# A change to a kernel

A Trainium2 kernel in Tile. Each change is traced through the code before it is run; then its result is given, and at the end why.

## The inputs

From the reference program:

~~~python
D_MODEL = 1024
BATCH = 1
SEQ = 1024
DEPTH = 1
CHUNK = 64
D_MIX = D_MODEL
N_GROUPS = 4
GW = D_MIX // N_GROUPS
HEAD_DIM = 64
N_HEADS_GROUP = GW // HEAD_DIM
ATTN_LEFT_CHUNKS = 8
N_BAND = ATTN_LEFT_CHUNKS + 1
REL_CLIP = 256
ATTN_SCALE = HEAD_DIM ** -0.5
NEG_INF = -1e30
RWKV_W_RANK = 32
RWKV_A_RANK = 32
RWKV_G_RANK = 64
RWKV_GN_EPS = HEAD_DIM * 1e-5
LRU_CONV = 4
LRU_C = 8.0
LRU_BLOCKS = N_HEADS_GROUP
LRU_BLOCK_DIM = GW // LRU_BLOCKS
ATTN_COLS = 3 * GW
HGRN_COLS = 4 * GW
RWKV_COLS = 3 * GW + RWKV_W_RANK + RWKV_A_RANK + RWKV_G_RANK
LRU_COLS = 2 * GW
D_IN = ATTN_COLS + HGRN_COLS + RWKV_COLS + LRU_COLS
MLP_HIDDEN = 4 * D_MODEL
RMS_EPS = 1e-6
kernel_name = 'hybrid_chunk_causal_block'
~~~

The reference program's inputs, by name, type and shape:

~~~text
x: float32 [1, 1024, 1024]
norm_mix_pre: float32 [1, 1024]
norm_mix_post: float32 [1, 1024]
norm_mlp_pre: float32 [1, 1024]
norm_mlp_post: float32 [1, 1024]
w_in: float32 [1, 1024, 3200]
w_out: float32 [1, 1024, 1024]
attn_rel_bias: float32 [1, 4, 513]
hgrn_lb_logits: float32 [1, 256]
hgrn_norm: float32 [1, 256]
rwkv_mu: float32 [1, 896]
rwkv_w0: float32 [1, 256]
rwkv_w2: float32 [1, 32, 256]
rwkv_a0: float32 [1, 256]
rwkv_a2: float32 [1, 32, 256]
rwkv_g2: float32 [1, 64, 256]
rwkv_k_k: float32 [1, 256]
rwkv_k_a: float32 [1, 256]
rwkv_r_k: float32 [1, 4, 64]
rwkv_ln_w: float32 [1, 256]
rwkv_ln_b: float32 [1, 256]
lru_conv_w: float32 [1, 4, 256]
lru_conv_b: float32 [1, 256]
lru_wa: float32 [1, 4, 64, 64]
lru_ba: float32 [1, 256]
lru_wx: float32 [1, 4, 64, 64]
lru_bx: float32 [1, 256]
lru_lambda: float32 [1, 256]
mlp_w1: float32 [1, 1024, 4096]
mlp_w2: float32 [1, 4096, 1024]
~~~

## The kernel

This version passes the check below. Parts that the changes do not touch are left out, as marked.

~~~python
import math
from contextlib import ExitStack
import concourse.bass as bass
import concourse.tile as tile
from concourse import mybir
from concourse._compat import with_exitstack
F32 = mybir.dt.float32
F32R = mybir.dt.float32r
BF16 = mybir.dt.bfloat16
I32 = mybir.dt.int32
AF = mybir.ActivationFunctionType
ALU = mybir.AluOpType
AX = mybir.AxisListType
MULT, ADD, SUB, MAX, MIN = ALU.mult, ALU.add, ALU.subtract, ALU.max, ALU.min
PSUM = bass.MemoryType.PSUM
DRAM = bass.MemoryType.DRAM
P = 128
D = 1024
SEQ = 1024
# ... lines 20 to 32 stand in the diff
for _name, _w in (("g_pre", 8), ("g_mlp", 8), ("mu", 7), ("w0", 2), ("a0", 2), ("k_k", 2), ("k_a", 2),
                  ("cw", 8), ("cb", 2), ("ba", 2), ("bx", 2), ("lam", 2)):
    VEC[_name] = _n
    _n += _w
NVEC = _n
W_LO, W_K, W_R, W_V = 2560, 2048, 1792, 2304
H_Q, H_F, H_I, H_G = 768, 1024, 1280, 1536
A_Q, A_K, A_V = 0, 256, 512
L_X, L_G = 2688, 2944
# ... lines 42 to 50 left out
def body(ctx: ExitStack, tc: tile.TileContext, A: dict, out: bass.AP, dbg=None, stop_after=None):
    nc = tc.nc
    V, S, G, T = nc.vector, nc.scalar, nc.gpsimd, nc.tensor
    const = ctx.enter_context(tc.tile_pool(name="const", bufs=1))
    dram = ctx.enter_context(tc.tile_pool(name="dram", bufs=1, space=DRAM))
    small = ctx.enter_context(tc.tile_pool(name="small", bufs=2))
    uid = [0]
    def nm(base):
        uid[0] += 1
        return f"{base}_{uid[0]}"
    def bank(name, tag="pa"):
        return psp.tile([P, 512], F32, tag=tag, name=nm(name), bufs=PB[tag])
    def load(name, shape, pool=const):
# ... lines 64 to 71 stand in the diff
    G.memset(bcol[:, 0:1], RMS_EPS)
# ... lines 73 to 78 stand in the diff
        return vecs[:, c:c + 1]
    consts = {}
    def load_consts():
        for name, shape in (("cmask", [P, 512]), ("masks", [P, 2 * P]), ("bones", [P, 2]), ("rkw", [P, 4]),
                            ("lo2", [P, 256]), ("lnw", [P, 256]), ("lnb", [P, 256]), ("hnorm", [P, 256]),
                            ("lgate", [P, 512])):
            consts[name] = load(name, shape, keep)
        lm = ub("lm")[:, 0:6 * CH]
        nc.sync.dma_start(lm, A["lmask"])
        lm8 = keep.tile([P, 6 * CH], mybir.dt.uint8, tag="lm8", name="lm8")
        V.tensor_copy(lm8[:], lm)
        consts["lmask"] = lm8
# ... lines 91 to 123 stand in the diff
        return mx.tile([P, 512], dt, tag="uc", name=nm(name), bufs=NC)
    def ud(name, dt=F32):
        return mx.tile([P, 512], dt, tag="ud", name=nm(name), bufs=ND)
    def ud3(name, w, dt=F32):
        return mx.tile([P, 512 // w, w], dt, tag="ud", name=nm(name), bufs=ND)
    def ub3(name, w, dt=F32):
# ... lines 130 to 135 stand in the diff
    hlast = [keep.tile([P, 1], F32, name=f"hlast{j}") for j in range(2)]
    kk = [keep.tile([P, SEQ], F32, name=f"kk{j}") for j in range(2)]
    vv = keep.tile([P, NK, 256], F32, name="vv")
    sp8 = keep.tile([P, 4], F32, name="sp8")
    zqs = [keep.tile([P, 4, 2, CH], F32, name=f"zq{i}") for i in range(2)]
    rs1 = keep.tile([P, 4], F32, name="rs1")
    hS = [keep.tile([P, CH], F32, name=f"hS{j}") for j in range(2)]
    wsrc = {}
    off = 0
    for c, w in win_groups():
        wsrc[c] = [A["win"][off + i] for i in range(w // P)]
        off += w // P
    x1d = dram.tile([SEQ, D], F32, name="x1d")
    mixd = [dram.tile([NK, P, TH], F32, name=f"mixd{i}") for i in range(2)]
    def norm_split(hf, xs, rb):
        hs = []
# ... lines 152 to 154 left out
            hi = hp.tile([P, TH], F32R, tag="hh", name=nm("hh"))
            lo = hp.tile([P, TH], F32R, tag="hl", name=nm("hl"), bufs=10)
# ... lines 157 to 160 left out
        h = hp.tile([P, TH], F32, tag="hl", name=nm("xT"), bufs=10)
        nc.sync.dma_start(h[:], A["xT"][:, k, hf * TH:(hf + 1) * TH])
        return h
    def inv_rms(pss, rs):
        S.activation(rs[:], pss, AF.Sqrt, bias=B_EPS, scale=1.0 / D)
        V.reciprocal(rs[:], rs[:])
    def spread(rs):
        rb = bank("rb", "fm")
        for t in range(4):
            dg = small.tile([P, P], F32, tag="pdg", name=nm("pdg"))
            V.tensor_scalar(dg[:], ident[:], rs[:, t:t + 1], None, MULT)
# ... lines 172 to 191 stand in the diff
        ss = small.tile([P, 4], F32, tag="prs", name=nm("prs"))
        for t in range(4):
            xt = wpool[0].tile([P, 1024], F32, tag="wr", name=nm("xsq"), bufs=2)
            nc.sync.dma_start(xt[:], A["x"][TH + t * P:TH + (t + 1) * P, :])
            S.activation(xt[:], xt[:], AF.Square, accum_out=ss[:, t:t + 1])
        inv_rms(ss[:], rs1)
    def prep1():
        xs = {k: xload(1, k) for k in range(2)}
        def get(k):
            h = xs[k]
            if k > 0 and k + 1 < NK:
                xs[k + 1] = xload(1, k + 1)
# ... lines 204 to 210 stand in the diff
            ks = slice(k * P, (k + 1) * P)
            T.matmul(ps[:], wh[:, ks], hi[:], start=(k == 0), stop=False)
            T.matmul(ps[:], wh[:, ks], lo[:], start=False, stop=False)
            T.matmul(ps[:], wl[:, ks], hi[:], start=False, stop=(k == NK - 1))
        return ps
    def proj_tm(hs, col):
        pss = [bank("tm", "fm") for _ in range(2)]
        for i, src in enumerate(wsrc[col]):
# ... lines 219 to 237 left out
        om = consts["om"]
        tmp = u("shtmp")
        S.activation(tmp[:], ps[:], AF.Identity, scale=om[:, j:j + 1])
        xs = u(name)
# ... lines 242 to 249 left out
        om = consts["om"]
# ... lines 251 to 257 left out
        al, be, kt, rt, vt = [], [], [], [], []
# ... lines 259 to 385 left out
        p1 = bank("p1")
# ... lines 387 to 391 left out
        T1 = u3("T1", 32)
# ... lines 393 to 395 left out
        p2 = bank("p2")
# ... lines 397 to 405 left out
        st = small.tile([P, 16, 6], F32, tag="st", name=nm("st"), bufs=1)
# ... lines 407 to 518 left out
    def to_mix(y, hf, f0, tile2k, ptag):
        for j in range(2):
            pm = bank("pm", ptag)
            for t in range(4):
                T.transpose(pm[:, t * P:(t + 1) * P], y[t // 2][:, t % 2, j * P:(j + 1) * P], ident[:])
            m = tile2k("mx")
            S.copy(m[:], pm[:])
            nc.sync.dma_start(mixd[hf][f0 + j], m[:])
# ... lines 527 to 547 stand in the diff
        for j in range(2):
            pq = proj_fm(hs, H_Q + j * P)
            q2 = ub("q2")
            S.activation(q2[:], pq[:], AF.Tanh, scale=0.5)
            V.scalar_tensor_tensor(q2[:], q2[:], 1.0, pq[:], ADD, MULT)
# ... lines 553 to 555 left out
        pi = proj_tm(hs, H_I)
# ... lines 557 to 559 left out
        pg = proj_tm(hs, H_G)
# ... lines 561 to 566 left out
        for j in range(2):
            key, cum, q2 = fq[j]
            G.tensor_tensor(gg[j][:], gg[j][:],
                            consts["hnorm"][:, j * P:(j + 1) * P].unsqueeze(1).to_broadcast([P, 4, P]), MULT)
            att = [ub3("att", P) for _ in range(2)]
# ... lines 572 to 589 stand in the diff
                for p in range(2):
                    r = slice(64 * p, 64 * p + 64)
                    up = lambda t: t[r].rearrange("p (t b two h) -> p t b two h", t=4, two=2, h=h)[:, :, :, 1, :]
                    V.tensor_tensor(zq[r, :, p, :].rearrange("p t (b h) -> p t b h", h=h), up(z), up(q2), MULT)
                pz = bank("pz", "ph")
                for t in range(4):
                    T.matmul(pz[:, t * P:(t + 1) * P], z[:, t * P:(t + 1) * P], zq[:, t, :, :].rearrange("p a b -> p (a b)"), start=True, stop=True)
                for p in range(2):
                    V.copy_predicated(att[p][:].rearrange("p t (b two h) -> p t b two h", two=2, h=h)[:, :, :, 1, :],
                                      lmask[:, li * CH:(li + 1) * CH].rearrange("p (b h) -> p b h", h=h).unsqueeze(1)
# ... lines 600 to 606 stand in the diff
            dots = small.tile([P, 4, 2], F32, tag="dots", name=nm("dots"))
            S.copy(dots[:], pdt[:, 0:8].rearrange("p (t h) -> p t h", h=2))
            qe = ub("qe")
            S.activation(qe[:], cum[:], AF.Exp)
            lamz = small.tile([P, 8], F32, tag="lamz", name=nm("lamz"))
            qe3, c38 = c3(qe[:]), c3(cum[:])
            S.copy(lamz[:], qe3[:, :, CH - 1])
            V.tensor_tensor(qe[:], qe[:], q2[:], MULT)
# ... lines 615 to 621 stand in the diff
            ket = ub3("ket", P)
            S.copy(ket[:], pke[:].rearrange("p (t f) -> p t f", f=P))
            sall = ub3("sall", CH)
            for cc in range(2):
                pin = bank("pin", "ph")
# ... lines 627 to 688 left out
            bias = mx.tile([P, 640], F32, tag="bias", name=nm("bias"), bufs=1)
# ... lines 690 to 711 left out
                pt = mx.tile([P, 5, P], F32, tag="pt", name=nm("pt"), bufs=2)
# ... lines 713 to 730 left out
    def lru_setup():
# ... lines 732 to 739 left out
        V.memset(w[2][:], 1.0 / 17)
        for n in (15, 13, 11, 9, 7, 5, 3, 1):
            V.tensor_tensor(w[2][:], w[2][:], w[1][:], MULT)
# ... lines 743 to 758 stand in the diff
                if hf:
# ... lines 760 to 824 stand in the diff
                        hi, lo = mhl[k]
                        tsl = slice(t * P, (t + 1) * P)
                        cs = slice(c * 512, (c + 1) * 512)
                        T.matmul(pss[t][:], hi[:, tsl], wh[:, cs], start=(k == 0), stop=False)
                        T.matmul(pss[t][:], hi[:, tsl], wl[:, cs], start=False, stop=False)
# ... lines 830 to 1008 stand in the diff
            load_consts()
            lru_setup()
# ... lines 1011 to 1028 stand in the diff
    f = {k: np.asarray(v) for k, v in inputs.items()}
    a = {}
    x = f["x"][0]
    a["x"] = x
    a["xT"] = x.T.reshape(NK, P, SEQ).transpose(1, 0, 2)
    w_in = f["w_in"][0]
    tiles = []
# ... lines 1036 to 1042 left out
    cw = f["lru_conv_w"][0]
# ... lines 1044 to 1052 left out
    same = s_ // CH == t_ // CH
# ... lines 1054 to 1079 left out
    a["lgate"] = g.reshape(P, 512)
    rel = np.clip(np.arange(640)[None, :] - 512 - np.arange(P)[:, None], -256, 256) + 256
    ab = f["attn_rel_bias"][0][:, rel]
    ab[:, :CH, 576:] = -1e30
    ab[:, CH:, :CH] = -1e30
# ... lines 1085 to 1091 stand in the diff
    import concourse.bacc as bacc
    from concourse.bass_utils import run_bass_kernel_spmd
    a = pack(inputs)
# ... lines 1095 to 1102 left out
~~~

## The check

Each version is built for the chip and then run in the instruction-level simulator with its race detector on. The run must end, and the outputs must be finite and agree with the reference within bounds. A version can fail by a data race, a semaphore race, a deadlock, NaN or inf, wrong values, a read of memory that it has not written, or a refusal by the build. The simulator fills memory that was never written with NaN and refuses most reads of bytes that still belong to an earlier tile. Tile gives a tile its slot at its first write; tiles of one tag take their slots in the order in which the code first writes them, while other ready work may be reordered; a deadlock over slots is found when the kernel is built.

## Change 1, to the kernel above

~~~diff
--- before.py
+++ after.py
@@ -20,13 +20,19 @@
 TH = 512
 NK = 8
 NHID = 32
-NA, NB, NC, ND = 18, 13, 7, 5
+NA, NB, NC, ND = 18, 11, 5, 5
 PB = {"fm": 2, "pa": 2, "py": 1, "pb": 2, "ph": 1}
 CH = 64
 RMS_EPS = 1e-6
 GN_EPS = 64 * 1e-5
+GELU_C = math.sqrt(2.0 / math.pi)
 DECAY_C = math.exp(-0.5)
-ORDER = ("ALH", "HAL")
+PRIO_UP = 400
+NFILL = 3
+NWR, NHL, NHO, NS1, NHL2, NY = 4, 6, 4, 4, 3, 4
+GROUPS = (1, 3, 4, 4, 4)
+ORDER = ("RALH", "RHAL")
+PRIO = {"p1": 700, "R0": 0, "A0": 0, "L0": 0, "H0": 0, "R1": 200, "A1": 0, "L1": 200, "H1": 0}
 LEVELS = (32, 16, 8, 4, 2, 1)
 VEC = {}
 _n = 0
@@ -64,8 +70,8 @@
         t = pool.tile(shape, F32, tag=name, name=name)
         nc.sync.dma_start(t[:], A[name])
         return t
-    vecs = load("vecs", [P, NVEC])
-    ident = load("ident", [P, P])
+    vecs = const.tile([P, NVEC], F32, tag="vecs", name="vecs")
+    ident = const.tile([P, P], F32, tag="ident", name="ident")
     ones = const.tile([P, P], F32, tag="ones", name="ones")
     G.memset(ones[:], 1.0)
     bcol = const.tile([P, 4], F32, tag="bcol", name="bcol")
@@ -73,6 +79,8 @@
     G.memset(bcol[:, 1:2], -math.log(2.0))
     G.memset(bcol[:, 2:3], 4.0 * RMS_EPS)
     G.memset(bcol[:, 3:4], GN_EPS)
+    warm = const.tile([P, 1], F32, tag="warm", name="warm")
+    S.activation(warm[:], bcol[:, 0:1], AF.Sqrt)
     B_EPS, B_LN, B_4EPS, B_GN = (bcol[:, i:i + 1] for i in range(4))
     def vec(name, i=0):
         c = VEC[name] + i
@@ -91,33 +99,35 @@
         om = keep.tile([P, 25], F32, tag="om", name="om")
         V.tensor_scalar(om[:, 0:7], vecs[:, VEC["mu"]:VEC["mu"] + 7], -1.0, 1.0, MULT, ADD)
         V.tensor_scalar(om[:, 9:11], vecs[:, VEC["k_k"]:VEC["k_k"] + 2], -1.0, None, MULT)
-        V.tensor_scalar(om[:, 11:13], vecs[:, VEC["ba"]:VEC["ba"] + 2], -1.0, None, MULT)
         for i, name in ((13, "bx"), (15, "k_k"), (17, "k_a"), (21, "w0"), (23, "a0")):
             V.tensor_scalar(om[:, i:i + 2], vecs[:, VEC[name]:VEC[name] + 2], 0.5, None, MULT)
         V.tensor_scalar(om[:, 19:21], om[:, 17:19], -1.0, 1.0, MULT, ADD)
         consts["om"] = om
-    def wload(src):
+    def wload(src, eng=None):
         wp = wpool[0]
         raw = wp.tile([P, 1024], F32, tag="wr", name=nm("wr"), bufs=2)
         nc.sync.dma_start(raw[:], src)
         hi = wp.tile([P, 1024], F32R, tag="wh", name=nm("wh"))
         S.copy(hi[:], raw[:])
         lo = wp.tile([P, 1024], F32R, tag="wl", name=nm("wl"))
-        G.tensor_tensor(lo[:], raw[:], hi[:].bitcast(F32), SUB)
+        (eng or G).tensor_tensor(lo[:], raw[:], hi[:].bitcast(F32), SUB)
         return hi, lo
     def split(eng_lo, hi, lo, src, scale=None):
         S.copy(hi, src)
         eng_lo.tensor_tensor(lo, src, hi.bitcast(F32), SUB)
     part1 = ctx.enter_context(ExitStack())
     wpool = [part1.enter_context(tc.tile_pool(name="wp", bufs=2))]
-    psp = part1.enter_context(tc.tile_pool(name="psp", bufs=1, space=PSUM))
+    psp_ = ctx.enter_context(ExitStack())
+    psp = psp_.enter_context(tc.tile_pool(name="psp", bufs=1, space=PSUM))
     hp = part1.enter_context(tc.tile_pool(name="hp", bufs=8))
-    keep = part1.enter_context(tc.tile_pool(name="keep", bufs=1))
-    mx = part1.enter_context(tc.tile_pool(name="mx", bufs=2))
+    ma = part1.enter_context(tc.tile_pool(name="ma", bufs=2))
+    right = ctx.enter_context(ExitStack())
+    keep = right.enter_context(tc.tile_pool(name="keep", bufs=1, side="right"))
+    mx = right.enter_context(tc.tile_pool(name="mx", bufs=2, side="right"))
     def u(name, dt=F32):
-        return mx.tile([P, 512], dt, tag="ua", name=nm(name), bufs=NA)
+        return ma.tile([P, 512], dt, tag="ua", name=nm(name), bufs=NA)
     def u3(name, w, dt=F32):
-        return mx.tile([P, 512 // w, w], dt, tag="ua", name=nm(name), bufs=NA)
+        return ma.tile([P, 512 // w, w], dt, tag="ua", name=nm(name), bufs=NA)
     def ub(name, dt=F32):
         return mx.tile([P, 512], dt, tag="ub", name=nm(name), bufs=NB)
     def uc(name, dt=F32):
@@ -130,6 +140,7 @@
         return mx.tile([P, 512 // w, w], dt, tag="ub", name=nm(name), bufs=NB)
     def w4(name, shape):
         return mx.tile(shape, F32, tag="w4", name=nm(name), bufs=2)
+    early = {}
     lastc = keep.tile([P, 7], F32, name="lastc")
     cum_dummy = None
     x3c = [keep.tile([P, 3], F32, name=f"x3c{j}") for j in range(2)]
@@ -172,20 +183,24 @@
             T.matmul(rb[:, t * P:(t + 1) * P], ones[:], dg[:], start=True, stop=True)
         return rb
     def prep0():
-        xs = []
-        sq = [u("sqa") for _ in range(2)]
+        xs, sqs = [], []
         for k in range(NK):
             h = xload(0, k)
             xs.append(h)
-            if k == 0:
-                S.activation(sq[0][:], h[:], AF.Square)
-            else:
-                S.activation(sq[1][:], h[:], AF.Square)
-                V.tensor_tensor(sq[0][:], sq[0][:], sq[1][:], ADD)
+            sq = u("sqa")
+            S.activation(sq[:], h[:], AF.Square)
+            sqs.append(sq)
+            if k == 3:
+                nc.sync.dma_start(vecs[:], A["vecs"])
+                nc.sync.dma_start(ident[:], A["ident"])
+            if k:
+                V.tensor_tensor(sqs[0][:], sqs[0][:], sq[:], ADD)
+        for c in (W_LO, W_K):
+            early[c] = wload(wsrc[c][0])
         pss = bank("pst", "fm")
         rs = small.tile([P, 4], F32, tag="prs", name=nm("prs"))
         for t in range(4):
-            T.matmul(pss[:, t:t + 1], sq[0][:, t * P:(t + 1) * P], ones[:, 0:1], start=True, stop=True)
+            T.matmul(pss[:, t:t + 1], sqs[0][:, t * P:(t + 1) * P], ones[:, 0:1], start=True, stop=True)
         inv_rms(pss[:, 0:4], rs)
         return norm_split(0, lambda k: xs[k], spread(rs))
     def stats1():
@@ -204,7 +219,7 @@
             return h
         return norm_split(1, get, spread(rs1))
     def proj_fm(hs, col):
-        wh, wl = wload(wsrc[col][0])
+        wh, wl = early.pop(col) if col in early else wload(wsrc[col][0])
         ps = bank("fm", "fm")
         for k in range(NK):
             hi, lo = hs[k]
@@ -527,21 +542,19 @@
     def hgrn(hf, hs):
         lmask = consts["lmask"][:]
         fq, pfs = [], []
+        kp = mx.tile([P, 2, 512], F32, tag="kp", name=nm("kp"), bufs=1)
         for j in range(2):
             pf = proj_fm(hs, H_F + j * P)
-            ab = ub("fabs")
-            S.activation(ab[:], pf[:], AF.Abs)
-            S.activation(ab[:], ab[:], AF.Exp, scale=-1.0)
-            pfs.append((pf, ab))
-        for pf, ab in pfs:
-            S.activation(ab[:], ab[:], AF.Ln, bias=1.0)
+            S.activation(kp[:, j, :], pf[:], AF.Abs)
+            S.activation(kp[:, j, :], kp[:, j, :], AF.Exp, scale=-1.0)
+            pfs.append(pf)
+        S.activation(kp[:], kp[:], AF.Ln, bias=1.0)
         for j in range(2):
-            pf, ab = pfs[j]
+            pf, key = pfs[j], kp[:, j, :]
             lf = ub("lf")
-            V.scalar_tensor_tensor(lf[:], pf[:], 0.0, ab[:], MIN, SUB)
-            key = ab
-            V.tensor_tensor(key[:], lf[:], pf[:], SUB)
-            S.activation(key[:], key[:], AF.Exp, bias=B_LN)
+            V.scalar_tensor_tensor(lf[:], pf[:], 0.0, key, MIN, SUB)
+            V.tensor_tensor(key, lf[:], pf[:], SUB)
+            S.activation(key, key, AF.Exp, bias=B_LN)
             cum = ub("cum")
             V.tensor_tensor_scan(cum[:], consts["cmask"][:], lf[:], 0.0, MULT, ADD)
             fq.append((key, cum))
@@ -572,18 +585,18 @@
             for p in range(2):
                 G.memset(att[p][:], 0.0)
             for li, h in enumerate(LEVELS):
-                v4 = lambda t: t[:].rearrange("p (b two h) -> p b two h", two=2, h=h)
+                v4 = lambda t: t.rearrange("p (b two h) -> p b two h", two=2, h=h)
                 z = ub("z")
-                z4 = v4(z)
+                z4 = v4(z[:])
                 if h > 1:
-                    c4 = v4(cum)
+                    c4 = v4(cum[:])
                     ref = c4[:, :, 0, h - 1:h].to_broadcast([P, TH // (2 * h), h])
                     G.tensor_tensor(z4[:, :, 1, :], c4[:, :, 1, :], ref, SUB)
                     G.tensor_tensor(z4[:, :, 0, :], ref, c4[:, :, 0, :], SUB)
                     S.activation(z[:], z[:], AF.Exp)
                     V.tensor_tensor(z4[:, :, 0, :], z4[:, :, 0, :], v4(key)[:, :, 0, :], MULT)
                 else:
-                    G.tensor_tensor(z4[:, :, 1, :], v4(cum)[:, :, 1, :], v4(cum)[:, :, 0, :], SUB)
+                    G.tensor_tensor(z4[:, :, 1, :], v4(cum[:])[:, :, 1, :], v4(cum[:])[:, :, 0, :], SUB)
                     S.activation(z4[:, :, 1, :], z4[:, :, 1, :], AF.Exp)
                     G.tensor_copy(z4[:, :, 0, :], v4(key)[:, :, 0, :])
                 zq = zqs[li % 2]
@@ -600,7 +613,7 @@
                                       .to_broadcast([P, 4, CH // h, h]),
                                       pz[:].rearrange("p (t c b h) -> p t c b h", t=4, c=2, h=h)[:, :, p])
             dq = ub("dq")
-            G.tensor_tensor(dq[:], q2[:], key[:], MULT)
+            G.tensor_tensor(dq[:], q2[:], key, MULT)
             pdt = bank("pdt", "ph")
             for t in range(4):
                 T.matmul(pdt[:, 2 * t:2 * t + 2], dq[:, t * P:(t + 1) * P], consts["bones"][:], start=True, stop=True)
@@ -615,7 +628,7 @@
             ke = ub("ke")
             G.tensor_tensor(c3(ke[:]), c38[:, :, CH - 1:CH].to_broadcast([P, 8, CH]), c38, SUB)
             S.activation(ke[:], ke[:], AF.Exp)
-            V.tensor_tensor(ke[:], ke[:], key[:], MULT)
+            V.tensor_tensor(ke[:], ke[:], key, MULT)
             pke = bank("pke", "ph")
             for t in range(4):
                 T.transpose(pke[:, t * P:(t + 1) * P], ke[:, t * P:(t + 1) * P], ident[:])
@@ -743,16 +756,17 @@
             V.tensor_scalar(w[2][:], w[2][:], 1.0 / n, None, ADD)
         V.tensor_tensor(w[2][:], w[2][:], w[0][:], MULT)
         V.tensor_scalar(w[3][:], lam, -1.0, 0.0, MULT, MAX)
-        V.tensor_scalar(w[2][:], w[2][:], 16.0, None, MULT)
-        V.scalar_tensor_tensor(sp8[:, 0:2], w[3][:], 8.0, w[2][:], MULT, ADD)
+        V.tensor_scalar(w[2][:], w[2][:], 8.0, None, MULT)
+        V.scalar_tensor_tensor(sp8[:, 0:2], w[3][:], 4.0, w[2][:], MULT, ADD)
         V.tensor_scalar(sp8[:, 2:4], sp8[:, 0:2], -1.0, None, MULT)
     def lru(hf, hs):
         om = consts["om"]
         st = []
+        cvp = mx.tile([P, 2, TH], F32, tag="cvp", name=nm("cvp"), bufs=1)
         for j in range(2):
             px = proj_fm(hs, L_X + j * P)
-            cv = uc("cv")
-            S.activation(cv[:], px[:], AF.Identity, scale=vec("cw", 6 + j), bias=vec("cb", j))
+            cv = cvp[:, j, :]
+            S.activation(cv, px[:], AF.Identity, scale=vec("cw", 6 + j), bias=vec("cb", j))
             for i in (2, 1, 0):
                 sh = 3 - i
                 V.scalar_tensor_tensor(cv[:, sh:], px[:, 0:TH - sh], vec("cw", 2 * i + j), cv[:, sh:], MULT, ADD)
@@ -760,65 +774,71 @@
                     V.scalar_tensor_tensor(cv[:, 0:sh], x3c[j][:, i:3], vec("cw", 2 * i + j), cv[:, 0:sh], MULT, ADD)
             if hf == 0:
                 V.tensor_copy(x3c[j][:], px[:, TH - 3:TH])
-            gates = []
+            pgs = []
             for i in range(2):
                 pg = bank("plg", "ph")
-                T.matmul(pg[:], consts["lgate"][:, (2 * i + j) * P:(2 * i + j + 1) * P], cv[:], start=True, stop=True)
+                T.matmul(pg[:], consts["lgate"][:, (2 * i + j) * P:(2 * i + j + 1) * P], cv, start=True, stop=True)
                 g = uc("lg")
                 if i == 0:
-                    S.activation(g[:], pg[:], AF.Exp, scale=-1.0, bias=om[:, 11 + j:12 + j])
-                    V.tensor_scalar(g[:], g[:], 1.0, None, ADD)
-                    V.reciprocal(g[:], g[:])
+                    e = uc("le")
+                    V.tensor_scalar(e[:], pg[:], vec("ba", j), 0.0, ADD, MIN)
+                    S.activation(e[:], e[:], AF.Exp)
+                    S.activation(g[:], pg[:], AF.Abs, bias=vec("ba", j))
+                    S.activation(g[:], g[:], AF.Tanh, scale=0.5)
+                    V.scalar_tensor_tensor(g[:], g[:], 1.0, e[:], ADD, MULT)
                 else:
                     S.activation(g[:], pg[:], AF.Tanh, scale=0.5, bias=om[:, 13 + j:14 + j])
-                gates.append(g)
-            gr, gi = gates
+                pgs.append(g)
+            gr, gi = pgs
+            V.scalar_tensor_tensor(gi[:], gi[:], 1.0, cv, ADD, MULT)
             th = uc("lth")
             S.activation(th[:], gr[:], AF.Tanh, scale=sp8[:, j:j + 1])
             a = gr
             S.activation(a[:], gr[:], AF.Exp, scale=sp8[:, 2 + j:3 + j])
-            V.scalar_tensor_tensor(gi[:], gi[:], 1.0, cv[:], ADD, MULT)
-            sq = cv
-            S.activation(sq[:], a[:], AF.Square)
-            V.scalar_tensor_tensor(sq[:], sq[:], 1.0, th[:], ADD, MULT)
-            st.append((a, gi, sq))
-        for a, gi, sq in st:
-            S.activation(sq[:], sq[:], AF.Sqrt, scale=0.25)
+            S.activation(cv, a[:], AF.Square)
+            V.scalar_tensor_tensor(cv, cv, 1.0, th[:], ADD, MULT)
+            st.append((a, gi, cv))
+        S.activation(cvp[:], cvp[:], AF.Sqrt, scale=0.25)
         for j in range(2):
             a, gi, sq = st[j]
-            V.tensor_tensor(gi[:], gi[:], sq[:], MULT)
-            hh = sq
-            V.tensor_tensor_scan(hh[:], a[:], gi[:], 0.0 if hf == 0 else hlast[j][:], MULT, ADD)
+            V.tensor_tensor(gi[:], gi[:], sq, MULT)
+            V.tensor_tensor_scan(sq, a[:], gi[:], 0.0 if hf == 0 else hlast[j][:], MULT, ADD)
             if hf == 0:
-                G.tensor_copy(hlast[j][:], hh[:, TH - 1:TH])
-        pgs = [proj_fm(hs, L_G + j * P) for j in range(2)]
+                G.tensor_copy(hlast[j][:], sq[:, TH - 1:TH])
         for j in range(2):
-            S.activation(st[j][1][:], pgs[j][:], AF.Gelu_apprx_tanh)
-        for j in range(2):
-            ge, hh = st[j][1], st[j][2]
-            V.tensor_tensor(hh[:], hh[:], ge[:], MULT)
+            pg = proj_fm(hs, L_G + j * P)
+            a, w, hh = st[j]
+            S.activation(w[:], pg[:], AF.Square)
+            V.tensor_scalar(w[:], w[:], GELU_C * 0.044715, GELU_C, MULT, ADD)
+            V.tensor_tensor(w[:], w[:], pg[:], MULT)
+            S.activation(w[:], w[:], AF.Tanh)
+            V.scalar_tensor_tensor(w[:], w[:], 1.0, pg[:], ADD, MULT)
+            V.scalar_tensor_tensor(hh, hh, 0.5, w[:], MULT, MULT)
             if dbg:
-                dbg(f"yd{hf}{j}", hh)
-            nc.sync.dma_start(mixd[hf][6 + j], hh[:])
-    def out0():
-        gm = [u("gpost1") for _ in range(2)]
-        for n in range(2):
-            nc.sync.dma_start(gm[n][:], A["gpost"][:, n * 512:(n + 1) * 512])
-        ss = small.tile([P, 4, 2], F32, tag="oss0", name="oss0", bufs=1)
-        rs = small.tile([P, 4], F32, tag="ors0", name="ors0", bufs=1)
+                dbg(f"yd{hf}{j}", cvp[:, j:j + 1, :])
+            nc.sync.dma_start(mixd[hf][6 + j], hh)
+    gm = []
+    def out_load(hf):
         mhl = []
         for k in range(NK):
             m = hp.tile([P, TH], F32, tag="hl", name=nm("mraw"), bufs=10)
-            nc.sync.dma_start(m[:], mixd[0][k])
+            nc.sync.dma_start(m[:], mixd[hf][k])
             hi = hp.tile([P, TH], F32R, tag="hh", name=nm("mh"))
             lo = hp.tile([P, TH], F32R, tag="hl", name=nm("ml"), bufs=10)
             split(V, hi[:], lo[:], m[:])
             mhl.append((hi, lo))
+        return mhl
+    def out_mm(hf, mhl):
+        if hf == 0:
+            for n in range(2):
+                gm.append(u("gpost"))
+                nc.sync.dma_start(gm[n][:], A["gpost"][:, n * 512:(n + 1) * 512])
+        ss = small.tile([P, 4, 2], F32, tag="oss", name=nm("oss"))
         ys = {}
         for n in range(2):
             pss = [bank("po", "fm" if t < 2 else "pa") for t in range(4)]
             for k2 in range(4):
-                wh, wl = wload(A["wout"][n, k2])
+                wh, wl = wload(A["wout"][n, k2], V if hf else G)
                 for t in range(4):
                     for c in range(2):
                         k = 2 * k2 + c
@@ -830,179 +850,303 @@
                         T.matmul(pss[t][:], lo[:, tsl], wh[:, cs], start=False, stop=(k == NK - 1))
             for t in range(4):
                 y = u("yo")
-                V.tensor_copy(y[:], pss[t][:])
-                junk = u("junk")
-                S.activation(junk[:], pss[t][:], AF.Square, accum_out=ss[:, t, n:n + 1])
-                ys[t, n] = y
+                S.activation(y[:], pss[t][:], AF.Square, accum_out=ss[:, t, n:n + 1])
+                if n == 0:
+                    V.tensor_copy(y[:], pss[t][:])
+                ys[t, n] = (y, y if n == 0 else pss[t])
+        return ys, ss
+    def residual(hf, ys, ss):
+        rs = small.tile([P, 4], F32, tag="ors", name=nm("ors"))
+        V.tensor_tensor(rs[:], ss[:, :, 0], ss[:, :, 1], ADD)
+        inv_rms(rs[:], rs)
+        s2 = small.tile([P, 4, 2], F32, tag="oss", name=nm("oss"))
         for t in range(4):
-            V.tensor_tensor(rs[:, t:t + 1], ss[:, t, 0:1], ss[:, t, 1:2], ADD)
-        inv_rms(rs[:], rs)
+            r = slice(hf * TH + t * P, hf * TH + (t + 1) * P)
+            for n in (1, 0):
+                ns = slice(n * 512, (n + 1) * 512)
+                y, src = ys[t, n]
+                xt = u("xres")
+                nc.sync.dma_start(xt[:], A["x"][r, ns])
+                V.scalar_tensor_tensor(y[:], src[:], rs[:, t:t + 1], gm[n][:], MULT, MULT)
+                (V if n else G).tensor_tensor(y[:], y[:], xt[:], ADD)
+                nc.sync.dma_start(x1d[r, ns], y[:])
+                S.activation(xt[:], y[:], AF.Square, accum_out=s2[:, t, n:n + 1])
+        r2 = small.tile([P, 4], F32, tag="mrs", name=nm("mrs"))
+        V.tensor_tensor(r2[:], s2[:, :, 0], s2[:, :, 1], ADD)
+        inv_rms(r2[:], r2)
         for t in range(4):
             for n in range(2):
+                y = ys[t, n][0]
+                if n:
+                    V.tensor_scalar(y[:], y[:], r2[:, t:t + 1], None, MULT)
+                else:
+                    S.mul(y[:], y[:], r2[:, t:t + 1])
+    def part2():
+        right.close()
+        pw1 = ctx.enter_context(tc.tile_pool(name="pw1", bufs=1, side="right", reuse_waits="tile"))
+        ctx2 = ctx.enter_context(ExitStack())
+        pb0 = ctx2.enter_context(tc.tile_pool(name="pb0", bufs=1, side="right", reuse_waits="tile"))
+        raw0_ = ctx2.enter_context(ExitStack())
+        praw0 = raw0_.enter_context(tc.tile_pool(name="praw0", bufs=1, side="right", reuse_waits="tile"))
+        raw0 = [praw0.tile([P, TH], F32, name=f"raw0{k}") for k in range(NK)]
+        B1 = [(pb0.tile([P, TH], F32R, name=f"b1h{k}"), pb0.tile([P, TH], F32R, name=f"b1l{k}")) for k in range(NK)]
+        def raw(name):
+            return pw1.tile([P, 1024], F32, tag="wr", name=nm(name), bufs=NWR)
+        nhl = [0]
+        hl2 = []
+        def hl(name):
+            nhl[0] += 1
+            if hl2 and nhl[0] % (NHL + NHL2) >= NHL:
+                t = hl2[0].tile([P, 2, 512], F32R, tag="hl2", name=nm(name), bufs=NHL2)
+            else:
+                t = pw1.tile([P, 2, 512], F32R, tag="hl", name=nm(name), bufs=NHL)
+            return t
+        def parts(src, name, eng):
+            t = hl(name)
+            S.copy(t[:, 0, :], src)
+            eng.tensor_tensor(t[:, 1, :], src, t[:, 0, :].bitcast(F32), SUB)
+            return t[:, 0, :], t[:, 1, :]
+        hd = [dram.tile([2, P, SEQ], F32, name=f"hd{p}") for p in range(NHID // 2)]
+        def mm1(ps, w, b, start, stop):
+            wh, wl = w
+            for k in range(4):
+                ks = slice(k * P, (k + 1) * P)
+                bh, bl = b[k]
+                T.matmul(ps[:], wh[:, ks], bh[:], start=(start and k == 0), stop=False, skip_group_check=True)
+                T.matmul(ps[:], wh[:, ks], bl[:], start=False, stop=False, skip_group_check=True)
+                T.matmul(ps[:], wl[:, ks], bh[:], start=False, stop=(stop and k == 3), skip_group_check=True)
+        def relu2(dst, src):
+            S.activation(dst, src, AF.Relu)
+            S.activation(dst, dst, AF.Square)
+        def ho(name):
+            return pw1.tile([P, 512], F32, tag="ho", name=nm(name), bufs=NHO)
+        def put(p, i, j, h):
+            nc.sync.dma_start(hd[p][i, :, j * 512:(j + 1) * 512], h[:])
+        def up_first(p):
+            r0 = raw("w1")
+            nc.sync.dma_start(r0[:], A["w1"][2 * p])
+            w = [parts(r0[:, i * 512:(i + 1) * 512], "w11", G) for i in range(2)]
+            a = bankm("pa_")
+            mm1(a, w[0], B1[0:4], True, True)
+            s1 = pw1.tile([P, 512], F32, tag="s1", name=nm("s1"), bufs=NS1)
+            S.copy(s1[:], a[:])
+            return r0, a, s1, w[1]
+        def up_c11(p, a, w):
+            mm1(a, w, B1[4:8], False, True)
+            h = ho("ho")
+            S.activation(h[:], a[:], AF.Relu)
+            V.scalar_tensor_tensor(h[:], a[:], 0.0, h[:], MAX, MULT)
+            put(p, 0, 0, h)
+        def up_rest(p, r0, a, s1, w12, Bt):
+            B22, T1, T2, T3, T4 = Bt
+            r1 = raw("w1")
+            nc.sync.dma_start(r1[:], A["w1"][2 * p + 1])
+            A11, A12, A21, A22 = r0[:, 0:512], r0[:, 512:], r1[:, 0:512], r1[:, 512:]
+            sa = psc.tile([P, 512], F32, tag="sa", name=nm("sa"), bufs=2)
+            G.tensor_tensor(sa[:], A21, A22, ADD)
+            c = bankm("pc_")
+            mm1(c, parts(sa[:], "s1", G), T1, True, True)
+            s5 = psc.tile([P, 512], F32, tag="s5", name=nm("s5"), bufs=2)
+            S.copy(s5[:], c[:])
+            V.tensor_tensor(sa[:], sa[:], A11, SUB)
+            b = bankm("pb_")
+            mm1(b, parts(sa[:], "s2", G), T2, True, True)
+            s6 = psc.tile([P, 512], F32, tag="s6", name=nm("s6"), bufs=2)
+            V.tensor_tensor(s6[:], s1[:], b[:], ADD)
+            V.tensor_tensor(A21, A11, A21, SUB)
+            d = bankm("pd_")
+            mm1(d, parts(A21, "s3", G), T3, True, True)
+            V.tensor_tensor(s5[:], s5[:], d[:], ADD)
+            if p >= NFILL:
+                up_c11(p, a, w12)
+            V.tensor_tensor(A12, A12, sa[:], SUB)
+            mm1(c, parts(A12, "s4", V), B22, False, True)
+            h = ho("ho")
+            V.tensor_tensor(h[:], s6[:], c[:], ADD)
+            relu2(h[:], h[:])
+            put(p, 0, 1, h)
+            mm1(d, parts(A22, "w22", V), T4, False, True)
+            for j, z in enumerate((d, s5)):
+                h = ho("ho")
+                V.tensor_tensor(h[:], s6[:], z[:], ADD)
+                relu2(h[:], h[:])
+                put(p, 1, j, h)
+        y0, ss0 = out_mm(0, out_load(0))
+        m1 = out_load(1)
+        residual(0, y0, ss0)
+        def h2t(ys, k, newbank):
+            ps = newbank("h2")
+            for t in range(4):
+                T.transpose(ps[:, t * P:(t + 1) * P], ys[t, k // 4][0][:, (k % 4) * P:(k % 4 + 1) * P], ident[:])
+            return ps
+        for k in range(NK):
+            ps = h2t(y0, k, lambda n: bank(n, "pb"))
+            S.mul(raw0[k][:], ps[:], vec("g_mlp", k))
+            S.copy(B1[k][0][:], raw0[k][:])
+            V.scalar_tensor_tensor(B1[k][1][:], ps[:], vec("g_mlp", k), B1[k][0][:].bitcast(F32), MULT, SUB)
+        y1, ss1 = out_mm(1, m1)
+        residual(1, y1, ss1)
+        psp_.close()
+        ps2 = ctx.enter_context(tc.tile_pool(name="ps2", bufs=1, space=PSUM, reuse_waits="tile"))
+        def bankm(name):
+            return ps2.tile([P, 512], F32, tag="m", name=nm(name), bufs=8)
+        fst = []
+        def fill(p):
+            fst.append(up_first(p))
+            up_c11(p, fst[p][1], fst[p][3])
+        with tc.high_priority(offset=PRIO_UP):
+            for p in range(NFILL):
+                fill(p)
+        part1.close()
+        pb1_ = ctx2.enter_context(ExitStack())
+        pb1 = pb1_.enter_context(tc.tile_pool(name="pb1", bufs=1, reuse_waits="tile"))
+        raw1_ = pb1_.enter_context(ExitStack())
+        praw1 = raw1_.enter_context(tc.tile_pool(name="praw1", bufs=1, reuse_waits="tile"))
+        raw1 = [praw1.tile([P, TH], F32, name=f"raw1{k}") for k in range(NK)]
+        Bt = [[(pb1.tile([P, TH], F32R, name=f"bt{i}h{k}"), pb1.tile([P, TH], F32R, name=f"bt{i}l{k}"))
+               for k in range(4)] for i in range(5)]
+        def bsplit(i, k, src, eng):
+            split(eng, Bt[i][k][0][:], Bt[i][k][1][:], src)
+        for k in range(4):
+            g0, g1 = vec("g_mlp", k), vec("g_mlp", k + 4)
+            b12, b22 = raw1[k][:], raw1[k + 4][:]
+            b11, b21 = raw0[k][:], raw0[k + 4][:]
+            pt = h2t(y1, k, bankm)
+            S.mul(b12, pt[:], g0)
+            V.scalar_tensor_tensor(b11, pt[:], g0, b11, MULT, SUB)
+            bsplit(1, k, b11, V)
+            pt = h2t(y1, k + 4, bankm)
+            S.mul(b22, pt[:], g1)
+            V.scalar_tensor_tensor(b11, pt[:], g1, b11, MULT, SUB)
+            bsplit(2, k, b11, G)
+        for k in range(4):
+            b12, b22 = raw1[k][:], raw1[k + 4][:]
+            b11, b21 = raw0[k][:], raw0[k + 4][:]
+            G.tensor_tensor(b12, b22, b12, SUB)
+            bsplit(3, k, b12, V)
+            bsplit(0, k, b22, G)
+            V.tensor_tensor(b11, b21, b11, SUB)
+            bsplit(4, k, b11, V)
+        raw1_.close()
+        raw0_.close()
+        psc = pb1_.enter_context(tc.tile_pool(name="psc", bufs=1, reuse_waits="tile"))
+        for p in range(NHID // 2):
+            if p < NFILL:
+                up_rest(p, *fst[p], Bt)
+            else:
+                up_rest(p, *up_first(p), Bt)
+        ctx2.close()
+        p2 = ctx.enter_context(tc.tile_pool(name="p2", bufs=1, reuse_waits="tile"))
+        hl2.append(p2)
+        acc = [[p2.tile([P, 512], F32, name=f"acc{i}{t}") for t in range(4)] for i in range(7)]
+        nraw = [0]
+        def raw2(name):
+            i = nraw[0] // 4 % (NY + 1)
+            nraw[0] += 1
+            if i == 0:
+                return raw(name)
+            return p2.tile([P, 1024], F32, tag="wr2", name=nm(name), bufs=4 * NY)
+        def tsum(name):
+            return p2.tile([P, 512], F32, tag="ts", name=nm(name), bufs=8)
+        def group(g, ps_, last):
+            ab = []
+            for p in ps_:
+                a0, a1, b0, b1 = (raw2(n) for n in ("ha", "ha", "wb", "wb"))
+                nc.sync.dma_start(a0[:], hd[p][0])
+                nc.sync.dma_start(a1[:], hd[p][1])
+                nc.sync.dma_start(b0[:], A["w2"][2 * p])
+                nc.sync.dma_start(b1[:], A["w2"][2 * p + 1])
+                lo, hi = slice(0, 512), slice(512, 1024)
+                ab.append(dict(A11=a0[:, lo], A21=a0[:, hi], A12=a1[:, lo], A22=a1[:, hi],
+                               B11=b0[:, lo], B12=b0[:, hi], B21=b1[:, lo], B22=b1[:, hi]))
+            def tt(eng, q, o, x, y, op):
+                if o not in q:
+                    q[o] = tsum(o)[:]
+                eng.tensor_tensor(q[o], q[x], q[y], op)
+            order = (0, 1, 4, 5, 2, 6, 3) if last else (0, 4, 5, 6, 1, 2, 3)
+            for i in order:
+                banks = [bankm("q") for _ in range(4)]
+                for n, (p, q) in enumerate(zip(ps_, ab)):
+                    if i == 4:
+                        tt(V, q, "S", "A21", "A22", ADD)
+                        tt(V, q, "T", "B12", "B11", SUB)
+                    elif i == 5:
+                        tt(V, q, "S", "S", "A11", SUB)
+                        tt(V, q, "T", "B22", "T", SUB)
+                    elif i == 6:
+                        tt(V, q, "A21", "A11", "A21", SUB)
+                        tt(V, q, "B12", "B22", "B12", SUB)
+                    elif i == 2:
+                        tt(V, q, "S", "A12", "S", SUB)
+                    elif i == 3:
+                        tt(V, q, "T", "B21", "T", SUB)
+                    x, y = (("A11", "B11"), ("A12", "B21"), ("S", "B22"), ("A22", "T"), ("S", "T"), ("S", "T"),
+                            ("A21", "B12"))[i]
+                    ah, al = parts(q[x], "a2", G)
+                    bh, bl = parts(q[y], "b2", ENGB[i])
+                    for t in range(4):
+                        tsl = slice(t * P, (t + 1) * P)
+                        o = banks[t][:]
+                        T.matmul(o, ah[:, tsl], bh, start=(n == 0), stop=False, skip_group_check=True)
+                        T.matmul(o, ah[:, tsl], bl, start=False, stop=False, skip_group_check=True)
+                        T.matmul(o, al[:, tsl], bh, start=False, stop=(n == len(ps_) - 1), skip_group_check=True)
+                for t in range(4):
+                    if g == 0:
+                        S.copy(acc[i][t][:], banks[t][:])
+                    else:
+                        V.tensor_tensor(acc[i][t][:], acc[i][t][:], banks[t][:], ADD)
+                if last:
+                    finish(i)
+        def add(t, o, x, y):
+            V.tensor_tensor(acc[o][t][:], acc[x][t][:], acc[y][t][:], ADD)
+        gmt = []
+        def finish(i):
+            if i == 0:
+                m = raw("gmlp")
+                nc.sync.dma_start(m[:], A["gmlp"])
+                gmt.append(m)
+            for t in range(4):
+                if i == 1:
+                    add(t, 1, 0, 1)
+                elif i == 4:
+                    pass
+                elif i == 5:
+                    add(t, 5, 5, 0)
+                    add(t, 0, 5, 4)
+                elif i == 2:
+                    add(t, 2, 0, 2)
+                    rows_out(t, acc[1][t], acc[2][t])
+                elif i == 6:
+                    add(t, 4, 6, 0)
+                    add(t, 5, 5, 6)
+                elif i == 3:
+                    add(t, 3, 3, 5)
+                    rows_out(4 + t, acc[3][t], acc[4][t])
+        def rows_out(t, c0, c1):
+            r = slice(t * P, (t + 1) * P)
+            gm = gmt[0]
+            ss = small.tile([P, 4], F32, tag="fss", name=nm("fss"), bufs=4)
+            xt = raw("x1r")
+            nc.sync.dma_start(xt[:], x1d[r, :])
+            for n, c in ((1, c1), (0, c0)):
                 ns = slice(n * 512, (n + 1) * 512)
-                y = ys[t, n]
-                xt = u("xres")
-                nc.sync.dma_start(xt[:], A["x"][t * P:(t + 1) * P, ns])
-                V.scalar_tensor_tensor(y[:], y[:], rs[:, t:t + 1], gm[n][:], MULT, MULT)
-                V.tensor_tensor(y[:], y[:], xt[:], ADD)
-                nc.sync.dma_start(x1d[t * P:(t + 1) * P, ns], y[:])
-    def part2():
-        p2 = ctx.enter_context(tc.tile_pool(name="p2", bufs=1, reuse_waits="tile"))
-        ps2 = ctx.enter_context(tc.tile_pool(name="ps2", bufs=8, space=PSUM, reuse_waits="tile"))
-        wpool[0] = ctx.enter_context(tc.tile_pool(name="wp2", bufs=4, reuse_waits="tile"))
-        def bank2(name):
-            return ps2.tile([P, 512], F32, tag="ps2", name=nm(name))
-        def t512(tag, name, dt=F32):
-            return p2.tile([P, 512], dt, tag=tag, name=nm(name), bufs=2)
-        def hid(tag, name, dt=F32R):
-            return p2.tile([P, SEQ], dt, tag=tag, name=nm(name), bufs=6)
-        h2 = [(p2.tile([P, SEQ], F32R, name=f"h2h{k}"), p2.tile([P, SEQ], F32R, name=f"h2l{k}")) for k in range(NK)]
-        acc = [p2.tile([P, D], F32, name=f"acc{t}") for t in range(8)]
-        gm = p2.tile([P, D], F32, tag="gm", name="gpost")
-        nc.sync.dma_start(gm[:], A["gpost"])
-        junk = p2.tile([P, D], BF16, name="junk2")
-        def rows(t):
-            return slice(t * P, (t + 1) * P)
-        sst = small.tile([P, 2, 4], F32, tag="oss", name="oss", bufs=1)
-        def proj_out(hf):
-            ss = sst
-            mhl = []
-            for k2 in range(4):
-                hi, lo = hid("hidh", "mh"), hid("hidl", "ml")
-                for kk in range(2):
-                    cs = slice(kk * 512, (kk + 1) * 512)
-                    m = t512("hsq", "mraw")
-                    nc.sync.dma_start(m[:], mixd[hf][2 * k2 + kk])
-                    split(V, hi[:, cs], lo[:, cs], m[:])
-                mhl.append((hi, lo))
-            for n in range(2):
-                ns = slice(n * 512, (n + 1) * 512)
-                pss = [bank2("po") for t in range(4)]
-                for k2 in range(4):
-                    wh, wl = wload(A["wout"][n, k2])
-                    hi, lo = mhl[k2]
-                    for t in range(4):
-                        for kk in range(2):
-                            k = 2 * k2 + kk
-                            tsl = slice(kk * 512 + t * P, kk * 512 + (t + 1) * P)
-                            cs = slice(kk * 512, (kk + 1) * 512)
-                            T.matmul(pss[t][:], hi[:, tsl], wh[:, cs], start=(k == 0), stop=False)
-                            T.matmul(pss[t][:], hi[:, tsl], wl[:, cs], start=False, stop=False)
-                            T.matmul(pss[t][:], lo[:, tsl], wh[:, cs], start=False, stop=(k == NK - 1))
-                for t in range(4):
-                    S.copy(acc[4 * hf + t][:, ns], pss[t][:])
-                    S.activation(junk[:, ns], pss[t][:], AF.Square, accum_out=ss[:, n, t:t + 1])
-        def residual(hf):
-            ss = sst
-            rs = small.tile([P, 4], F32, tag="ors", name=nm("ors"))
-            V.tensor_tensor(rs[:], ss[:, 0, :], ss[:, 1, :], ADD)
-            inv_rms(rs[:], rs)
-            for t in range(4):
-                a = acc[4 * hf + t]
-                for n in range(2):
-                    ns = slice(n * 512, (n + 1) * 512)
-                    xt = t512("rl", "xres")
-                    nc.sync.dma_start(xt[:], A["x"][rows(4 * hf + t), ns])
-                    V.scalar_tensor_tensor(a[:, ns], a[:, ns], rs[:, t:t + 1], gm[:, ns], MULT, MULT)
-                    V.tensor_tensor(a[:, ns], a[:, ns], xt[:], ADD)
-                nc.sync.dma_start(x1d[rows(4 * hf + t), :], a[:])
-        def normed(hf):
-            ss = small.tile([P, 4], F32, tag="mss", name=nm("mss"))
-            for t in range(4):
-                a = acc[4 * hf + t]
-                if hf == 0:
-                    nc.sync.dma_start(a[:], x1d[rows(t), :])
-                S.activation(junk[:], a[:], AF.Square, accum_out=ss[:, t:t + 1])
-            r2 = small.tile([P, 4], F32, tag="mrs", name=nm("mrs"))
-            inv_rms(ss[:], r2)
-            for t in range(4):
-                a = acc[4 * hf + t]
-                V.tensor_scalar(a[:], a[:], r2[:, t:t + 1], None, MULT)
-        def to_h2(hf):
-            for k in range(NK):
-                ps = bank2("h2")
-                for t in range(4):
-                    T.transpose(ps[:, t * P:(t + 1) * P], acc[4 * hf + t][:, k * P:(k + 1) * P], ident[:])
-                hi, lo = (z[:, hf * TH:(hf + 1) * TH] for z in h2[k])
-                S.mul(hi, ps[:], vec("g_mlp", k))
-                V.scalar_tensor_tensor(lo, ps[:], vec("g_mlp", k), hi.bitcast(F32), MULT, SUB)
-        NG = 4
-        NGRP = NHID // NG
-        def up(w, hh, hl, n):
-            wh, wl = w
-            cs = slice(n * 512, (n + 1) * 512)
-            ps = bank2("m1")
-            for k in range(NK):
-                ks = slice(k * P, (k + 1) * P)
-                T.matmul(ps[:], wh[:, ks], h2[k][0][:, cs], start=(k == 0), stop=False)
-                T.matmul(ps[:], wh[:, ks], h2[k][1][:, cs], start=False, stop=False)
-                T.matmul(ps[:], wl[:, ks], h2[k][0][:, cs], start=False, stop=(k == NK - 1))
-            rl = t512("rl", "rl")
-            S.activation(rl[:], ps[:], AF.Relu)
-            hs_ = t512("hsq", "hsq")
-            V.scalar_tensor_tensor(hs_[:], ps[:], 0.0, rl[:], MAX, MULT)
-            S.copy(hh[:, cs], hs_[:])
-            G.tensor_tensor(hl[:, cs], hs_[:], hh[:, cs].bitcast(F32), SUB)
-        def down(g, t, n, ws, hids):
-            cs = slice(n * 512, (n + 1) * 512)
-            tsl = rows(t)
-            ps = bank2("m2")
-            for c in range(NG):
-                wh, wl = ws[c // 2]
-                wsl = slice((c % 2) * 512, (c % 2 + 1) * 512)
-                hh, hl = hids[c]
-                T.matmul(ps[:], hh[:, tsl], wh[:, wsl], start=(c == 0), stop=False)
-                T.matmul(ps[:], hh[:, tsl], wl[:, wsl], start=False, stop=False)
-                T.matmul(ps[:], hl[:, tsl], wh[:, wsl], start=False, stop=(c == NG - 1))
-            if g == 0:
-                V.tensor_copy(acc[t][:, cs], ps[:])
-            else:
-                V.tensor_tensor(acc[t][:, cs], acc[t][:, cs], ps[:], ADD)
-        normed(0)
-        proj_out(1)
-        to_h2(0)
-        residual(1)
-        normed(1)
-        w1s = [wload(A["w1"][c]) for c in range(NG)]
-        hids = [(hid("hidh", "hidh"), hid("hidl", "hidl")) for _ in range(NG)]
-        for c in range(NG):
-            up(w1s[c], *hids[c], 0)
-        to_h2(1)
-        for c in range(NG):
-            up(w1s[c], *hids[c], 1)
-        for g in range(NGRP):
-            if g > 0:
-                hids = []
-                for c in range(NG):
-                    w = wload(A["w1"][g * NG + c])
-                    hids.append((hid("hidh", "hidh"), hid("hidl", "hidl")))
-                    for n in range(2):
-                        up(w, *hids[c], n)
-            if g < NGRP - 1:
-                for n in range(2):
-                    ws = [wload(A["w2"][g, n, k2]) for k2 in range(NG // 2)]
-                    for t in range(8):
-                        down(g, t, n, ws, hids)
-        gm = p2.tile([P, D], F32, tag="gm", name="gmlp")
-        nc.sync.dma_start(gm[:], A["gmlp"])
-        g = NGRP - 1
-        ws = [[wload(A["w2"][g, n, k2]) for k2 in range(NG // 2)] for n in range(2)]
-        for t in range(8):
-            ss = small.tile([P, 4], F32, tag="fss", name=nm("fss"), bufs=4)
-            for n in range(2):
-                ns = slice(n * 512, (n + 1) * 512)
-                down(g, t, n, ws[n], hids)
-                S.activation(junk[:, ns], acc[t][:, ns], AF.Square, accum_out=ss[:, n:n + 1])
+                junk = tsum("junk")
+                S.activation(junk[:], c[:], AF.Square, accum_out=ss[:, n:n + 1])
+                V.tensor_tensor(c[:], c[:], gm[:, ns], MULT)
             V.tensor_tensor(ss[:, 2:3], ss[:, 0:1], ss[:, 1:2], ADD)
             S.activation(ss[:, 3:4], ss[:, 2:3], AF.Sqrt, bias=B_EPS, scale=1.0 / D)
             V.reciprocal(ss[:, 3:4], ss[:, 3:4])
-            for n in range(2):
+            for n, c in ((1, c1), (0, c0)):
                 ns = slice(n * 512, (n + 1) * 512)
-                xt = t512("rl", "x1r")
-                nc.sync.dma_start(xt[:], x1d[rows(t), ns])
-                V.scalar_tensor_tensor(acc[t][:, ns], acc[t][:, ns], ss[:, 3:4], gm[:, ns], MULT, MULT)
-                V.tensor_tensor(acc[t][:, ns], acc[t][:, ns], xt[:], ADD)
-                nc.sync.dma_start(out[rows(t), ns], acc[t][:, ns])
+                V.scalar_tensor_tensor(c[:], c[:], ss[:, 3:4], xt[:, ns], MULT, ADD)
+                nc.sync.dma_start(out[r, ns], c[:])
+        ENGB = (G, G, V, V, V, G, V)
+        p = 0
+        for g, n in enumerate(GROUPS):
+            group(g, range(p, p + n), g == len(GROUPS) - 1)
+            p += n
+    def early_by(n):
+        return tc.high_priority(offset=n) if n else ExitStack()
     for hf in range(2):
         if hf == 0:
             hs = prep0()
@@ -1011,18 +1155,15 @@
             for zq in zqs:
                 G.memset(zq[:], 0.0)
         else:
-            hs = prep1()
-        rwkv(hf, hs)
-        if hf == 0:
-            stats1()
-        if stop_after == f"rwkv{hf}":
-            return
+            with early_by(PRIO["p1"]):
+                hs = prep1()
         for f in ORDER[hf]:
-            {"A": attention, "L": lru, "H": hgrn}[f](hf, hs)
+            with early_by(PRIO[f + str(hf)]):
+                {"R": rwkv, "A": attention, "L": lru, "H": hgrn}[f](hf, hs)
+            if f == "R" and hf == 0:
+                stats1()
         if stop_after == f"mix{hf}":
             return
-    out0()
-    part1.close()
     part2()
 def pack(inputs):
     import numpy as np
@@ -1085,7 +1226,7 @@
     a["abias"] = ab
     a["wout"] = f["w_out"][0].reshape(4, 2, P, 2, 512).transpose(3, 0, 2, 1, 4).reshape(2, 4, P, 1024)
     a["w1"] = f["mlp_w1"][0].reshape(NK, P, NHID, P).transpose(2, 1, 0, 3).reshape(NHID, P, 1024)
-    a["w2"] = (f["mlp_w2"][0].reshape(8, 2, 2, P, 2, 512).transpose(0, 4, 1, 3, 2, 5).reshape(8, 2, 2, P, 1024))
+    a["w2"] = f["mlp_w2"][0].reshape(NHID, P, D)
     a["gpost"], a["gmlp"] = bc(f["norm_mix_post"][0]), bc(f["norm_mlp_post"][0])
     return {k: np.ascontiguousarray(v) for k, v in a.items()}
 def kernel(**inputs):
~~~

### Trace

1. Hunks in order.
- Constants: NB 13→11, NC 7→5; new NWR, NHL, NHO, NS1, NHL2, NY, GROUPS, PRIO.
- `vecs` and `ident` become bare tiles; `warm` added; `om[:, 11:13]` dropped; `wload` gets `eng`.
- Pools: `psp_` is split off, `ma` (tag ua) stays left, `keep` and `mx` go to the right side.
- `prep0`: eight `sqa` tiles, late loads, two early weights.
- `hgrn`: pair tile `kp`, with `key` an AP.
- `lru`: pair tile `cvp`, new sigmoid, hand-written gelu, `sp8` halved.
- Output projection and residual reordered; MLP rewritten as seven-product Winograd; `w2` repacked.
- Main loop takes priorities.

2. Are `vecs` and `ident` written before they are read? The loads sit at `if k == 3` in `prep0`. The first readers are `spread` and `norm_split` at the end of `prep0`, then `om` in `load_consts`, which follows it. The `warm` activation reads `bcol[:, 0:1]`, memset just above. Columns 11:13 of `om` had their printed reader in `lru`, now `vec("ba", j)`.

3. Early weights: two `wh` and two `wl` slots are held until `early.pop(col)`. A third `wload` then waits for the W_LO projection. The rwkv lines deciding its call order are left out; if W_LO or W_K comes first, one slot frees and then cycles.

4. `hgrn`: the two `fabs` tiles become `kp`, 4 KiB, and ub loses two slots, 4 KiB. `v4` now takes APs and every printed caller passes `z[:]`, `cum[:]` or `key`. The joint Ln follows both Exps. Values are unchanged.

5. `lru` gate: e = exp(min(x,0)), g = (1+tanh(|x|/2))·e = 2·sigmoid(x). `sp8` was 16 and 8, now 8 and 4, so the products agree. `gi` reads `cv` before `Square` overwrites it. Gelu: w = tanh(c·x·(1+0.044715x²)), then (w+1)·x·0.5·hh, the tanh form. Each Vector op has at most one PSUM tensor input.

6. Do five uc slots suffice? For j=0: g, e, g, th, four. At j=1, a0 and gi0 live; g, e, g bring five with e0 and th0 released; th1 takes e1's slot, freed once `gr` is formed. No cycle. Other uc users, if any, are in left-out lines.

7. Output projection: hl has ten slots. At k=7 seven lo, one raw and one lo make nine. `out_load(1)` waits on the first half's matmuls, which do not need it. For ua: gm 2, y0 8, xres 8 equals 18; y1 then takes released xres or y0 slots. PSUM n=1 banks live until `residual` reads them, before `psp_.close()`.

8. `part1.close()` precedes `h2t(y1, k, bankm)`, so y1 tiles are read after their pool closes. Left part1 is wp 24 KiB, hp 16+20, ma 36, in all 96 KiB; pb1 80 plus praw1 16 is also 96, so raw1 and Bt overlay ua slots. Can the new tiles clobber y1? The pools use `reuse_waits="tile"`, and a tile's release depends on all its accessors, later reads included, so writers wait.

9. Can that wait deadlock? The raw1[0] write may wait for a y1 tile which later `h2t` calls still read. Those calls need only PSUM: eight transposed blocks against `bufs=8`, and the three fill banks are freed by `up_c11`. All eight can finish with no raw1 write done; y1 is then released. The margin is zero banks, but the cycle does not close.

10. Up product. A11 = r0 low, A12 = r0 high, A21 and A22 from r1. T1 = B12−B11, T2 = B22−T1, T3 = B22−B12, and Bt[4] = B21−T2. s6 = P1+P6. Bank c holds P5, copied to s5, then gains S4·B22, giving C12 = s6+c. d = P7; s5 += d precedes d's second group. That group adds A22·(B21−T2), so C21 = s6+d and C22 = s6+s5. The second `mm1` has start False, and the Trainium skill's PSUM page states that a matmul without `first_mm` adds where the bit is set.

11. Slots in the up phase: wr 4: r0 of p=0..2 and r1 of p=0 fill it; r1 of p=1 takes p=0's release. s1 has four slots for three held plus one. hl has six; at most w12 and a live pair are held. p=3 and p=15 repeat the pattern.

12. Down product. `w2` is [32,128,1024]; hd[p][chunk] holds tokens on columns, matching A11..A22. In the last order 0,1,4,5,2,6,3: acc1 = P1+P2; acc5 = P6+P1; acc0 = acc5+P5; acc2 = acc0+P3; acc4 = P7+acc0; acc5 += P7; acc3 = −P4+acc5. These are C11, C12, C22, C21. S is formed at i=4, then 5, then 2; T at 4, 5, 3. ts needs 4×2=8, its count; junk takes S slots freed after i=2.

13. `raw2` sends p%5==0 to wr: p=15 takes all four. `finish(0)` then asks `raw("gmlp")` for a fifth. Deadlock? gmlp waits for a0 or b0, last used at i=6; `rows_out` at finish(2) needs gm. Steps i=6 and i=3 need PSUM banks freed by the acc adds, plus hl slots, none behind gm. Ready work may pass the stalled `rows_out`, and no later sync load is needed by i=6. The x1r loads then take b0, a1 and b1 after i=6 and i=3. It closes, given that reordering.

14. Space in the last phase: acc 57344, wr2 65536, ts 16384, hl2 12288, pw1 16384+24576+8192+8192 = 57344; total 208896. Const: vecs 192, ident 512, ones 512, bcol 32, warm 32 = 1280. Printed small tags: pdg 1024, st 384, fss 128, and prs, dots, lamz, oss, ors, mrs at 64 each = 1920. Sum 212096 against about 212,800 (about 208 KiB), about 700 bytes spare on the printed tags. Small tags on left-out lines could use some of it; the printed lines fit. The earlier phase is 200 KiB plus the same 3200 bytes, below this.

15. Engines: every G op has SBUF operands; `ENGB` and `psc` exist before their calls. DRAM traffic through `hd`, `x1d` and `mixd` is on Tile tensors, so stores precede loads.

16. No fault follows from the printed lines. Riskiest is the read of y1 after `part1.close()`, closed by the release that depends on all of a tile's accessors, later reads included, and by `tag="m", ... bufs=8`. Next are the gmlp slot and the space margin. The forecast is a pass, with a slot deadlock or a space refusal the main alternatives.

Verdict before the run: it passes the check (chance of passing: 73 in 100).

### Result

The version passed the check.

## Why change 1 passed

A near version deadlocked:

~~~text
DeadlockException: Deadlock detected!
Tile w1_1228_6975 (needed by I-6976, InstDMACopy from kernel.py::941) is waiting for a slot of tag 'wr' of pool 'pw1' (bufs=4); all of that tag's slots are held by w1_1196_6657, w1_1202_6695, w1_1208_6733, w1_1214_6771.
Tile ho_1213_6768 (needed by I-6769, InstActivation from kernel.py::935) is waiting for a slot of tag 'ho' of pool 'pw1' (bufs=2); all of that tag's slots are held by ho_1201_6692, ho_1207_6730.
[cut]
~~~

From that version to this one (the hunks that bear on the fault; 2 others are left out):

~~~diff
--- before.py
+++ after.py
@@ -29,6 +29,6 @@
 DECAY_C = math.exp(-0.5)
 PRIO_UP = 400
-NFILL = 4
-NWR, NHL, NHO, NS1, NHL2, NY = 4, 6, 2, 4, 3, 4
+NFILL = 3
+NWR, NHL, NHO, NS1, NHL2, NY = 4, 6, 4, 4, 3, 4
 GROUPS = (1, 3, 4, 4, 4)
 ORDER = ("RALH", "RHAL")
@@ -920,5 +920,7 @@
             S.activation(dst, dst, AF.Square)
         def ho(name):
-            return pw1.tile([P, SEQ], F32, tag="ho", name=nm(name), bufs=NHO)
+            return pw1.tile([P, 512], F32, tag="ho", name=nm(name), bufs=NHO)
+        def put(p, i, j, h):
+            nc.sync.dma_start(hd[p][i, :, j * 512:(j + 1) * 512], h[:])
         def up_first(p):
             r0 = raw("w1")
@@ -930,11 +932,11 @@
             S.copy(s1[:], a[:])
             return r0, a, s1, w[1]
-        def up_c11(a, w):
+        def up_c11(p, a, w):
             mm1(a, w, B1[4:8], False, True)
             h = ho("ho")
-            S.activation(h[:, 0:512], a[:], AF.Relu)
-            V.scalar_tensor_tensor(h[:, 0:512], a[:], 0.0, h[:, 0:512], MAX, MULT)
-            return h
-        def up_rest(p, r0, a, s1, w12, h0, Bt):
+            S.activation(h[:], a[:], AF.Relu)
+            V.scalar_tensor_tensor(h[:], a[:], 0.0, h[:], MAX, MULT)
+            put(p, 0, 0, h)
+        def up_rest(p, r0, a, s1, w12, Bt):
             B22, T1, T2, T3, T4 = Bt
             r1 = raw("w1")
@@ -956,17 +958,18 @@
             mm1(d, parts(A21, "s3", G), T3, True, True)
             V.tensor_tensor(s5[:], s5[:], d[:], ADD)
-            if h0 is None:
-                h0 = up_c11(a, w12)
+            if p >= NFILL:
+                up_c11(p, a, w12)
             V.tensor_tensor(A12, A12, sa[:], SUB)
             mm1(c, parts(A12, "s4", V), B22, False, True)
-            V.tensor_tensor(h0[:, 512:], s6[:], c[:], ADD)
-            relu2(h0[:, 512:], h0[:, 512:])
-            nc.sync.dma_start(hd[p][0], h0[:])
+            h = ho("ho")
+            V.tensor_tensor(h[:], s6[:], c[:], ADD)
+            relu2(h[:], h[:])
+            put(p, 0, 1, h)
             mm1(d, parts(A22, "w22", V), T4, False, True)
-            h1 = ho("ho")
-            V.tensor_tensor(h1[:, 0:512], s6[:], d[:], ADD)
-            V.tensor_tensor(h1[:, 512:], s5[:], s6[:], ADD)
-            relu2(h1[:], h1[:])
-            nc.sync.dma_start(hd[p][1], h1[:])
+            for j, z in enumerate((d, s5)):
+                h = ho("ho")
+                V.tensor_tensor(h[:], s6[:], z[:], ADD)
+                relu2(h[:], h[:])
+                put(p, 1, j, h)
         y0, ss0 = out_mm(0, out_load(0))
         m1 = out_load(1)
~~~

The place that could most easily have broken is the prefill. `up_first` loads `r0` from tag `wr`, and its slices `A11` and `A12`, split there by `parts`, are read again in `up_rest`, which first loads a second `wr` tile, `r1`. Each filled `r0` therefore holds its slot until its own `up_rest` runs.

With `NFILL = 3` and `NWR` 4, three `r0` leave one slot for `r1` of p=0. After that `up_rest` both tiles return, and r1 of p=1 and p=2 follow.

The near version had `NFILL = 4`. Its message shows `w1_1228_6975` waiting while four `w1` tiles hold all of `wr`. By the code these are the four `r0`, and the waiter is the first `r1`. No `r0` can be released without an `r1`, so this is a cycle by itself.

The second line, `ho_1213_6768` held off by `ho_1201_6692` and `ho_1207_6730`, comes from the full-width `h0`. `up_c11` filled half and `up_rest` the rest, so each stayed live across the prefill with `NHO` 2. Now `put(p, 0, 0, h)` stores a half-width tile at once, so no `ho` tile of the prefill waits on `up_rest`. Whether the `ho` change or the `NFILL` change alone suffices was not run.

The deciding rule, a slot held until the tile's last reader, follows from the code and the message.

On a chip. No chip run of this version is shown, and a pass in the simulator leaves that open.

The trace in hindsight. The forecast was right. Step 11 decided it: it counted three `r0` plus `r1` of p=0 in four `wr` slots, which is what the near version broke. Step 11 never examined tag `ho`, the other tag in the near message; `put` inside `up_c11` closes that. The recounts in steps 8, 9 and 14 hold: 96 KiB against 96 KiB, eight transposed blocks for eight banks, 212096 bytes for the printed tags against about 212,800. The pass settles the doubts on the gmlp slot (step 13), the y1 reads after `part1.close()`, and the space margin. Steps 3, 6 and 14 leaned on left-out lines, and step 13 on reordering.

To carry over. When a loop is prefilled before its main body runs, count for each tag the tiles that stay live until the body, plus those the first body trip must still load, against that tag's slots.
